# A change to a kernel

A Trainium2 kernel in Tile for eight cores. Each change is traced through the code before it is run; then its result is given, and at the end why.

## The inputs

From the reference program:

~~~python
D_MODEL = 1024
BATCH = 1
SEQ = 512
DEPTH = 2
CHUNK = 64
N_MIXERS = 2
EPS = 1e-6
SSD_EXPAND = 2
SSD_D_INNER = SSD_EXPAND * D_MODEL
SSD_HEAD_DIM = 64
SSD_N_HEADS = SSD_D_INNER // SSD_HEAD_DIM
SSD_N_GROUPS = 8
SSD_HEADS_PER_GROUP = SSD_N_HEADS // SSD_N_GROUPS
SSD_D_STATE = 128
SSD_CONV_W = 4
SSD_BC_DIM = SSD_N_GROUPS * SSD_D_STATE
SSD_CONV_DIM = SSD_D_INNER + 2 * SSD_BC_DIM
SSD_IN_DIM = SSD_D_INNER + SSD_CONV_DIM + SSD_N_HEADS
SC_WIDTH = D_MODEL
SC_CONV_W = 3
FFN_HIDDEN = 2816
FFN_CONV_W = 3
N_SSD_LAYERS = (DEPTH + 1) // 2
N_SC_LAYERS = DEPTH // 2
kernel_name = "hybrid_ssd_shortconv_convffn_sandwich"
_drawn_inputs = setup_float32
def setup_float32(seed: int = 0) -> dict:
    key = jax.random.key(0)
    ks = jax.random.split(key, 20)
    f32 = jnp.float32
    nrm = lambda k, shape, s: jax.random.normal(k, shape, f32) * s
    x = jax.random.normal(ks[0], (BATCH, SEQ, D_MODEL), f32)
    gains = lambda k: 1.0 + nrm(k, (DEPTH, D_MODEL), 0.02)
    dt0 = jnp.exp(jax.random.uniform(ks[8], (N_SSD_LAYERS, SSD_N_HEADS), f32,
                                     np.float32(np.log(1e-3)), np.float32(np.log(1e-1))))
    return {
        "x": x,
        "mix_pre_g": gains(ks[1]),
        "mix_post_g": gains(ks[2]),
        "ffn_pre_g": gains(ks[3]),
        "ffn_post_g": gains(ks[4]),
        "ssd_w_in": nrm(ks[5], (N_SSD_LAYERS, D_MODEL, SSD_IN_DIM), D_MODEL ** -0.5),
        "ssd_conv_w": nrm(ks[6], (N_SSD_LAYERS, SSD_CONV_W, SSD_CONV_DIM), SSD_CONV_W ** -0.5),
        "ssd_conv_b": nrm(ks[7], (N_SSD_LAYERS, SSD_CONV_DIM), 0.01),
        "ssd_dt_bias": dt0 + jnp.log(-jnp.expm1(-dt0)),
        "ssd_A_log": jnp.log(jax.random.uniform(ks[9], (N_SSD_LAYERS, SSD_N_HEADS), f32, 1.0, 16.0)),
        "ssd_D": 1.0 + nrm(ks[10], (N_SSD_LAYERS, SSD_N_HEADS), 0.1),
        "ssd_norm_w": 1.0 + nrm(ks[11], (N_SSD_LAYERS, SSD_D_INNER), 0.02),
        "ssd_w_out": nrm(ks[12], (N_SSD_LAYERS, SSD_D_INNER, D_MODEL), SSD_D_INNER ** -0.5),
        "sc_w_in": nrm(ks[13], (N_SC_LAYERS, D_MODEL, 3 * SC_WIDTH), D_MODEL ** -0.5),
        "sc_conv_w": nrm(ks[14], (N_SC_LAYERS, SC_CONV_W, SC_WIDTH), SC_CONV_W ** -0.5),
        "sc_w_out": nrm(ks[15], (N_SC_LAYERS, SC_WIDTH, D_MODEL), SC_WIDTH ** -0.5),
        "ffn_w_up": nrm(ks[16], (DEPTH, D_MODEL, 2 * FFN_HIDDEN), D_MODEL ** -0.5),
        "ffn_conv_w": nrm(ks[17], (DEPTH, FFN_CONV_W, FFN_HIDDEN), FFN_CONV_W ** -0.5),
        "ffn_conv_b": nrm(ks[18], (DEPTH, FFN_HIDDEN), 0.01),
        "ffn_w_down": nrm(ks[19], (DEPTH, FFN_HIDDEN, D_MODEL), FFN_HIDDEN ** -0.5),
    }
def setup_float32(seed=0):
    import zlib
    import numpy as np
    out = dict(_drawn_inputs(seed))
    spreads = {}
    factors = {'ffn_post_g': 3.155, 'ssd_conv_b': 3.454, 'ffn_conv_b': 6.286}
    for name, (base, spread) in spreads.items():
        noise = np.random.default_rng([zlib.crc32(name.encode()), seed]).standard_normal(out[name].shape)
        drawn = base * np.exp(spread * noise) if base else spread * noise
        out[name] = __import__('jax').numpy.asarray(drawn.astype(out[name].dtype))
    for name, factor in factors.items():
        out[name] = (out[name] * factor).astype(out[name].dtype)
    return out
def setup_inputs():
    return {k: jnp.asarray(v).astype(jnp.bfloat16) for k, v in setup_float32(0).items()}
~~~

## The kernel

This version passes the check below.

~~~python
import concourse.bass as bass
from concourse import mybir
from concourse.masks import make_identity
A = mybir.AluOpType
F = mybir.ActivationFunctionType
BF = mybir.dt.bfloat16
F32 = mybir.dt.float32
ALL = ("core_a", "core_b", "hbm")
RG = [list(range(8))]
EPS = 1e-6
NJ = 4
T = 128
D = 1024
def input_shard_spec():
    return {
        "ssd_w_out": (None, ALL, None),
        "ffn_w_down": (None, ALL, None),
        "sc_w_out": (None, ALL, None),
        "ssd_norm_w": (None, ALL),
        "sc_conv_w": (None, None, ALL),
        "ffn_conv_w": (None, None, ALL),
        "ffn_conv_b": (None, ALL),
        "ssd_dt_bias": (None, ALL),
        "ssd_A_log": (None, ALL),
        "ssd_D": (None, ALL),
    }
def kernel(tc, ins, outs):
    from contextlib import ExitStack
    with ExitStack() as ctx:
        _Kernel(tc, ins, outs, ctx).build()
class _Kernel:
    def __init__(self, tc, ins, outs, ctx):
        self.tc, self.nc, self.ins, self.out = tc, tc.nc, ins, outs[0]
        self.ctx = ctx
        pool = lambda name, bufs, **k: ctx.enter_context(tc.tile_pool(name=name, bufs=bufs, **k))
        self.const = pool("const", 1)
        self.work = pool("work", 2)
        self.small = pool("small", 2)
        self.ps = pool("ps", 2, space=bass.MemoryType.PSUM)
        self.ps1 = pool("ps1", 1, space=bass.MemoryType.PSUM)
    def c(self, name, shape, dt=BF):
        return self.const.tile(shape, dt, name=name)
    def w(self, tag, shape, dt=BF):
        return self.work.tile(shape, dt, name=tag, tag=tag)
    def s(self, tag, shape, dt=F32):
        return self.small.tile(shape, dt, name=tag, tag=tag)
    def p(self, tag, shape, dt=F32):
        return (self.ps if tag in ("u2", "dn") else self.ps1).tile(shape, dt, name="ps_" + tag, tag=tag)
    def constants(self):
        nc = self.nc
        self.ident = self.c("ident", [128, 128])
        make_identity(nc, self.ident[:])
        self.ident4 = self.c("ident4", [4, 4], F32)
        nc.vector.tensor_copy(self.ident4[:], self.ident[0:4, 0:4])
        self.tri = self.c("tri", [128, 128])
        nc.gpsimd.memset(self.tri[:], 1.0)
        nc.gpsimd.affine_select(out=self.tri[:], in_=self.tri[:], compare_op=A.is_ge, fill=0.0, base=0,
                                pattern=[[1, 128]], channel_multiplier=-1)
        self.ones = self.c("ones", [128, 128])
        nc.gpsimd.memset(self.ones[:], 1.0)
        self.epst = self.c("epst", [128, 1], F32)
        nc.vector.memset(self.epst[:], EPS)
        self.sel = self.c("sel", [128, 16])
        with nc.allow_low_precision("0/1 selection matrix, exact"):
            nc.vector.tensor_reduce(out=self.sel[:], in_=self.ident[:].rearrange("p (s t) -> p t s", s=8),
                                    axis=mybir.AxisListType.X, op=A.add)
        self.eps2 = self.c("eps2", [128, 1], F32)
        nc.vector.memset(self.eps2[:], EPS * EPS)
        self.sele = self.c("sele", [128, 16])
        nc.vector.tensor_scalar(self.sele[:], self.sel[:], EPS * D / 2048, None, A.mult)
        self.mask4 = self.c("mask4", [128, 4, 128])
        for h in range(4):
            nc.vector.tensor_scalar(self.mask4[:, h, :], self.tri[:], 30000.0, -30000.0, A.mult, A.add)
    def loads(self):
        nc, ins = self.nc, self.ins
        pid = nc.sync.partition_id()
        def ld(out, in_):
            return nc.sync.dma_start(out=out, in_=in_)
        later = self.later = []
        cw, cb = ins["ssd_conv_w"], ins["ssd_conv_b"]
        x = ins["x"]
        self.xo = self.c("xo", [64, D])
        xs = x[0].rearrange("(j t) d -> j t d", j=NJ)[:, bass.ds(pid * 16, 16), :]
        ld(self.xo[:], xs)
        self.pr0 = self.c("pr0", [2, D])
        ld(self.pr0[:], ins["mix_pre_g"][:, :])
        wi = ins["ssd_w_in"][0].rearrange("(k p) c -> p k c", p=128)
        self.wx = self.c("wx", [128, 8, 256])
        self.wb = self.c("wb", [128, 8, 128])
        self.wc = self.c("wc", [128, 8, 128])
        self.wz = self.c("wz", [128, 8, 256])
        self.wdt = self.c("wdt", [128, 8, 4])
        ld(self.wx[:], wi[:, :, bass.ds(pid * 256 + 2048, 256)])
        ld(self.wb[:], wi[:, :, bass.ds(pid * 128 + 4096, 128)])
        ld(self.wdt[:], wi[:, :, bass.ds(pid * 4 + 6144, 4)])
        ld(self.wc[:], wi[:, :, bass.ds(pid * 128 + 5120, 128)])
        self.hp = self.c("hp", [128, 3, 4])
        self.prow = self.c("prow", [32, D])
        prow = self.prow
        nc.vector.memset(prow[:], 0.0)
        self.brow = self.c("brow", [128, 512])
        nc.vector.memset(self.brow[:], 0.0)
        ld(self.hp[:, 0, :], ins["ssd_dt_bias"][0:1, :].to_broadcast([128, 4]))
        ld(self.hp[:, 1, :], ins["ssd_A_log"][0:1, :].to_broadcast([128, 4]))
        ld(self.brow[0:1, 0:256], cb[:, bass.ds(pid * 256, 256)])
        ld(self.brow[0:1, 256:384], cb[:, bass.ds(pid * 128 + 2048, 128)])
        ld(self.brow[0:1, 384:512], cb[:, bass.ds(pid * 128 + 3072, 128)])
        ld(self.hp[:, 2, :], ins["ssd_D"][0:1, :].to_broadcast([128, 4]))
        pa = nc.gpsimd.partition_id()
        la = lambda out, in_: nc.gpsimd.dma_start(out=out, in_=in_)
        la(prow[8:12, 0:256], cw[0, :, bass.ds(pa * 256, 256)])
        la(prow[8:12, 256:384], cw[0, :, bass.ds(pa * 128 + 2048, 128)])
        la(prow[8:12, 384:512], cw[0, :, bass.ds(pa * 128 + 3072, 128)])
        def add(out, in_):
            later.append(lambda: ld(out, in_))
        for k in (0, 4):
            add(self.wz[:, k:k + 4, :], wi[:, k:k + 4, bass.ds(pid * 256, 256)])
        add(prow[13:14, 0:256], ins["ssd_norm_w"][0:1, :])
        for i, n in enumerate(("mix_pre_g", "mix_post_g", "ffn_pre_g", "ffn_post_g")):
            add(prow[2 * i:2 * i + 2, :], ins[n][:, :])
        add(prow[14:17, 0:128], ins["sc_conv_w"][0, :, :])
        add(prow[17:23, 0:352], ins["ffn_conv_w"][:, :, :].rearrange("l t i -> (l t) i"))
        add(prow[23:25, 0:352], ins["ffn_conv_b"][:, :])
        self.wo = self.c("wo", [128, 2, D])
        for b in range(2):
            add(self.wo[:, b, :], ins["ssd_w_out"][0, b * 128:b * 128 + 128, :])
        self.wg, self.wv, self.wd = [], [], []
        self.wsc = self.c("wsc", [128, 8, 3, 128])
        self.wso = self.c("wso", [128, D])
        for l in range(2):
            up = ins["ffn_w_up"][l].rearrange("(k p) c -> p k c", p=128)
            dn = ins["ffn_w_down"][l]
            g = self.c(f"wg{l}", [128, 8, 384])
            v = self.c(f"wv{l}", [128, 8, 384])
            d = self.c(f"wd{l}", [128, 3, D])
            nc.gpsimd.memset(g[:, :, 352:384], 0.0)
            nc.gpsimd.memset(v[:, :, 352:384], 0.0)
            for t, o in ((g, 0), (v, 2816)):
                for k in range(0, 8, 2):
                    add(t[:, k:k + 2, 0:352], up[:, k:k + 2, bass.ds(pid * 352 + o, 352)])
            for b, n in enumerate((128, 128, 96)):
                add(d[0:n, b, :], dn[b * 128:b * 128 + n, :])
            self.wg.append(g)
            self.wv.append(v)
            self.wd.append(d)
            if l == 0:
                ws = ins["sc_w_in"][0].rearrange("(k p) c -> p k c", p=128)
                for i in range(3):
                    for k in (0, 4):
                        add(self.wsc[:, k:k + 4, i, :], ws[:, k:k + 4, bass.ds(pid * 128 + i * 1024, 128)])
                add(self.wso[:], ins["sc_w_out"][0])
    def fetch(self, n, after=True):
        for _ in range(n):
            if self.later:
                i = self.later.pop(0)()
                if after:
                    self.tc.add_manual_dep(
                        i.ins, self.mark.ins.name,
                        mybir.DependencyInfo(mybir.DependencyClass.Sync, mybir.DependencyReason.DATA),
                        reason="pace the weight loads")
    def own_tokens(self):
        nc = self.nc
        px = self.p("u1", [128, 8, 64], BF)
        for k in range(8):
            nc.tensor.transpose(px[:, k, :], self.xo[:, k * 128:(k + 1) * 128], self.ident[0:64, 0:64])
        sq = self.w("sgs", [128, 8, 64])
        nc.scalar.activation(sq[:], px[:], F.Square)
        ss = self.p("ch", [128, 64])[:]
        for k in range(8):
            nc.tensor.matmul(ss, self.ones[:], sq[:, k, :], start=k == 0, stop=k == 7)
        pg = self.p("u2", [128, 8, 2], BF)
        for k in range(8):
            nc.tensor.transpose(pg[:, k, :], self.pr0[:, k * 128:(k + 1) * 128], self.ident[0:2, 0:2])
        g0 = self.c("g0", [128, 8], F32)
        nc.vector.tensor_copy(g0[:], pg[:, :, 0])
        xg = self.w("sgl", [128, 8, 64], F32)
        nc.vector.tensor_tensor(xg[:], px[:], g0[:].unsqueeze(2).to_broadcast([128, 8, 64]), A.mult)
        r = self.rstd(ss, D, [128, 64], "r0")
        for j in range(NJ):
            ob = self.s(f"ob0{j}", [128, 8, 16], BF)
            t = slice(16 * j, 16 * j + 16)
            self.mark = nc.vector.tensor_tensor(ob[:], xg[:, :, t], r[:, t].unsqueeze(1).to_broadcast([128, 8, 16]), A.mult)
            self.gather(0, j, ob)
        self.res = []
        for j in range(NJ):
            q = self.c(f"res{j}", [128, 8, 16], F32)
            nc.vector.tensor_copy(q[:], px[:, :, 16 * j:16 * j + 16])
            self.res.append(q)
    def warm(self, n):
        scr = self.p("cv", [128, 512])
        for _ in range(n):
            self.nc.tensor.matmul(scr[:], self.ident[:], self.mask4[:].rearrange("p h l -> p (h l)"), start=True, stop=True)
    def conv_params(self):
        nc = self.nc
        pt = self.p("u2", [128, 4, 32], BF)
        for k in range(4):
            nc.tensor.transpose(pt[:, k, :], self.prow[:, k * 128:(k + 1) * 128], self.ident[0:32, 0:32])
        self.cwt = self.c("cwt", [128, 4, 4], F32)
        nc.vector.tensor_copy(self.cwt[:], pt[:, :, 8:12])
        self.dg = self.c("dg", [128, 16, 128])
        for b in range(4):
            for t in range(4):
                nc.vector.tensor_scalar(self.dg[:, 4 * b + t, :], self.ident[:], self.cwt[:, b, t:t + 1], None, A.mult)
    def params(self):
        nc = self.nc
        pt = self.p("u2", [128, 8, 32], BF)
        for k in range(8):
            nc.tensor.transpose(pt[:, k, :], self.prow[:, k * 128:(k + 1) * 128], self.ident[0:32, 0:32])
        self.prm = self.c("prm", [128, 8, 32], F32)
        nc.vector.tensor_copy(self.prm[:], pt[:])
        prm = self.prm
        self.g_post = [prm[:, :, 2], prm[:, :, 6], prm[:, :, 3], prm[:, :, 7]]
        self.g_next = [prm[:, :, 4], prm[:, :, 1], prm[:, :, 5], None]
        self.dch = self.c("dch", [128, 2], F32)
        hd = self.hp[:, 2, :].rearrange("p (b e) -> p e b", e=2)
        for e in range(2):
            nc.vector.tensor_copy(self.dch[64 * e:64 * e + 64, :], hd[64 * e:64 * e + 64, e, :])
        self.dgd = self.c("dgd", [128, 2, 128])
        for b in range(2):
            nc.vector.tensor_scalar(self.dgd[:, b, :], self.ident[:], self.dch[:, b:b + 1], None, A.mult)
        for b in range(2):
            nc.vector.tensor_scalar(self.wo[:, b, :], self.wo[:, b, :], prm[:, b, 13:14], None, A.mult)
    def rstd(self, ss, n, shape, tag, eps=None):
        nc = self.nc
        l = self.s(tag + "l", shape)
        nc.scalar.activation(l[:], ss, F.Ln, bias=(eps or self.epst)[:], scale=1.0 / n)
        r = self.s(tag + "r", shape)
        nc.scalar.activation(r[:], l[:], F.Exp, scale=-0.5)
        return r
    def gather(self, s, j, ob):
        cc, hr = self.cc, self.hr[s, j]
        sem = cc.sems[16 + s * NJ + j]
        inc = cc.remote_dma_broadcast_einops(hr[:], ob[:].rearrange("p k t -> p (k t)"), remote_sem=sem,
                                             repeat="R p f -> S p R f")
        cc.wait_inc(sem, inc, acquire=[hr[:]])
        hv = hr[:].rearrange("p r (k t) -> p r k t", k=8)
        self.h[s, j] = lambda k: hv[:, :, k, :]
    def dt_all(self):
        nc = self.nc
        nega = self.c("nega", [128, 4], F32)
        nc.scalar.activation(nega[:], self.hp[:, 1, :], F.Exp)
        nc.vector.tensor_scalar(nega[:], nega[:], -1.0, None, A.mult)
        pd = self.p("sm", [128, 3, 16])
        pdt = self.p("dn", [4, 512])
        for j in range(NJ):
            self.in_proj(pdt[:, j * T:(j + 1) * T], lambda k: self.wdt[:, k, :], self.h[0, j])
        dtt = self.c("dtt", [4, 512], F32)
        nc.scalar.copy(dtt[:], pdt[:])
        yield
        for j in range(NJ):
            nc.tensor.transpose(pd[:, 0, 4 * j:4 * j + 4], dtt[:, j * T:(j + 1) * T], self.ident4[:])
        b44 = lambda v: v.unsqueeze(1).to_broadcast([128, 4, 4])
        sh = [128, 4, 4]
        v = self.c("dtv", sh, F32)
        nc.vector.tensor_tensor(v[:], pd[:, 0, :].rearrange("p (j h) -> p j h", j=4), b44(self.hp[:, 0, :]), A.add)
        e = self.c("dte", sh, F32)
        nc.scalar.activation(e[:], v[:], F.Abs)
        nc.scalar.activation(e[:], e[:], F.Exp, scale=-1.0)
        nc.scalar.activation(e[:], e[:], F.Ln, bias=1.0)
        self.dt = self.c("dt", sh, F32)
        nc.vector.scalar_tensor_tensor(self.dt[:], v[:], 0.0, e[:], A.max, A.add)
        a = self.c("dta", sh, F32)
        nc.vector.tensor_tensor(a[:], self.dt[:], b44(nega[:]), A.mult)
        ab = self.c("dtab", [128, 2, 16])
        self.ab = ab
        af = a[:].rearrange("p j h -> p (j h)")
        nc.vector.tensor_copy(ab[:, 0, :], af)
        nc.vector.tensor_tensor(ab[:, 1, :], af, ab[:, 0, :], A.subtract)
        yield
        for i in range(2):
            nc.tensor.matmul(pd[:, 1, :], self.tri[:], ab[:, i, :], start=i == 0, stop=i == 1)
        for i in range(2):
            nc.tensor.matmul(pd[:, 2, :], self.ones[:], ab[:, i, :], start=i == 0, stop=i == 1)
        self.nacs = self.c("nacs", [128, 16], F32)
        nc.vector.tensor_scalar(self.nacs[:], pd[:, 1, :], -1.0, None, A.mult)
        self.dec = self.c("dec", [128, 16], F32)
        nc.vector.tensor_tensor(self.dec[:], pd[:, 2, :], self.nacs[:], A.add)
        nc.scalar.activation(self.dec[:], self.dec[:], F.Exp)
        self.etot = self.c("etot", [128, 16], F32)
        nc.scalar.activation(self.etot[:], pd[:, 2, :], F.Exp)
        yield
    def decay(self, j):
        nc, ab = self.nc, self.ab
        rb = self.p("u1", [128, 4, 128])
        for hd in range(4):
            for i in range(2):
                c = 4 * j + hd
                nc.tensor.matmul(rb[:, hd, :], ab[:, i, c:c + 1].to_broadcast([128, 128]), self.tri[:],
                                 start=hd == 0 and i == 0, stop=True, skip_group_check=True)
        et = None
        if j > 0:
            et = self.w("et", [128, 4, 128])
            nc.scalar.activation(et[:], rb[:], F.Exp)
            yield
        nc.tensor.matmul(rb[:].rearrange("p h l -> p (h l)"), self.ident[:],
                         self.mask4[:].rearrange("p h l -> p (h l)"), start=False, stop=True, skip_group_check=True)
        lt = self.w("lt", [128, 4, 128])
        for hd in range(4):
            nc.scalar.activation(lt[:, hd, :], rb[:, hd, :], F.Exp, bias=self.nacs[:, 4 * j + hd:4 * j + hd + 1])
        self.ssd[j] = (et, lt)
        yield
    def sigmoid(self, src, shape, tag):
        nc = self.nc
        n = shape[1]
        e = self.w("sge", [128, 4, 128])[:, 0:n, :]
        nc.scalar.activation(e, src, F.Exp, scale=-1.0)
        nc.vector.tensor_scalar(e, e, 1e18, None, A.min)
        l = self.w("sgl", [128, 4, 128], F32)[:, 0:n, :]
        nc.scalar.activation(l, e, F.Ln, bias=1.0)
        sg = self.w("sgs", [128, 4, 128])[:, 0:n, :]
        nc.scalar.activation(sg, l, F.Exp, scale=-1.0)
        return sg
    def conv(self, out, buf, src, taps, w, bias):
        nc = self.nc
        for b in range(src.shape[1]):
            nc.scalar.activation(out[:, b, :], src[:, b, :], F.Identity, scale=w(b, taps - 1),
                                 bias=0.0 if bias is None else bias(b))
        for b in range(src.shape[1]):
            for t in range(taps - 1):
                nc.vector.scalar_tensor_tensor(out[:, b, :], buf[:, b, t:t + T], w(b, t), out[:, b, :], A.mult, A.add)
    def padded(self, key, j, blocks, pad):
        nc = self.nc
        t = self.w(f"pad{key}", [128, blocks, pad + T])
        if j == 0:
            nc.gpsimd.memset(t[:, :, 0:pad], 0.0)
        else:
            nc.gpsimd.tensor_copy(t[:, :, 0:pad], self.prev[key][:, :, T:T + pad])
        self.prev[key] = t
        return t
    def in_proj(self, dst, wt, h):
        for k in range(8):
            self.mark = self.nc.tensor.matmul(dst, wt(k), h(k), start=k == 0, stop=k == 7)
    def ssd_x(self, j):
        nc = self.nc
        h = self.h[0, j]
        pa = self.p("u1", [128, 4, 128])
        for b, wt in enumerate((self.wx[:, :, 0:128], self.wx[:, :, 128:256], self.wb[:], self.wc[:])):
            self.in_proj(pa[:, b, :], lambda k: wt[:, k, :], h)
        xb = self.padded("ssd", j, 4, 3)
        nc.scalar.copy(xb[:, :, 3:], pa[:])
        self.mid[0, j] = {"xb": xb}
    def ssd_z(self, j):
        nc = self.nc
        pz = self.p("u2", [128, 2, 128])
        for b in range(2):
            self.in_proj(pz[:, b, :], lambda k: self.wz[:, k, b * 128:b * 128 + 128], self.h[0, j])
            if b == 0:
                yield
        zs = self.sigmoid(pz[:], [128, 2, 128], "sz")
        zg = self.w("zg", [128, 2, 128])
        nc.vector.tensor_tensor(zg[:], pz[:], zs, A.mult)
        self.mid[0, j]["zg"] = zg
        yield
    def ssd_conv(self, j):
        nc, xb = self.nc, self.mid[0, j]["xb"]
        cv = self.p("cv", [128, 4, 128])
        for b in range(4):
            for t in range(4):
                nc.tensor.matmul(cv[:, b, :], self.dg[:, 4 * b + t, :], xb[:, b, t:t + T], start=t == 0, stop=False)
            nc.tensor.matmul(cv[:, b, :], self.brow[:, b * 128:b * 128 + 128], self.ones[:], start=False, stop=True)
        sg = self.sigmoid(cv[:], [128, 4, 128], "sx")
        xs = self.w("xs", [128, 4, 128])
        nc.vector.tensor_tensor(xs[:], cv[:], sg, A.mult)
        self.mid[0, j]["xs"] = xs
    def ssd_b(self, j):
        nc, m = self.nc, self.mid[0, j]
        et, lt = self.ssd[j]
        xs = m["xs"]
        sm = m["sm"] = self.p("sm", [128, 400])
        cb = sm[:, 0:128]
        nc.tensor.matmul(cb, xs[:, 2, :], xs[:, 3, :], start=True, stop=True)
        tr = self.p("u2", [128, 3, 128], BF)
        for b in range(3):
            nc.tensor.transpose(tr[:, b, :], xs[:, b, :], self.ident[:])
        xdt = m["xdt"] = self.w("xdt", [128, 4, 64])
        nc.vector.tensor_tensor(xdt[:], tr[:, 0:2, :].rearrange("p b (e q) -> p (b e) q", e=2),
                                self.dt[:, j, :].unsqueeze(2).to_broadcast([128, 4, 64]), A.mult)
        pl = m["pl"] = self.w("pl", [128, 4, 128])
        nc.vector.tensor_tensor(pl[:], lt[:], cb.unsqueeze(1).to_broadcast([128, 4, 128]), A.mult)
        if j > 0:
            ct = m["ct"] = self.w("ct", [128, 4, 128])
            nc.vector.tensor_tensor(ct[:], et[:], xs[:, 3:4, :].to_broadcast([128, 4, 128]), A.mult)
        if 0 < j < NJ - 1:
            sd = m["sd"] = self.w("stated", [128, 4, 64], F32)
            nc.gpsimd.tensor_tensor(sd[:], self.state[:],
                                    self.etot[:, 4 * j:4 * j + 4].unsqueeze(2).to_broadcast([128, 4, 64]), A.mult)
        if j < NJ - 1:
            bt = m["bt"] = self.w("bt", [128, 128])
            nc.scalar.copy(bt[:], tr[:, 2, :])
            xdd = m["xdd"] = self.w("xdd", [128, 4, 64])
            nc.gpsimd.tensor_tensor(xdd[:], xdt[:], self.dec[:, 4 * j:4 * j + 4].unsqueeze(2).to_broadcast([128, 4, 64]),
                                    A.mult)
    def ssd_y(self, j):
        nc, m = self.nc, self.mid[0, j]
        xs, xdt, pl = m["xs"], m["xdt"], m["pl"]
        y = self.p("u2", [128, 2, 128])
        for b in range(2):
            nc.tensor.matmul(y[:, b, :], self.dgd[:, b, :], xs[:, b, :], start=b == 0, stop=False, skip_group_check=True)
        for hd in range(4):
            o = y[64 * (hd % 2):64 * (hd % 2) + 64, hd // 2, :]
            nc.tensor.matmul(o, xdt[:, hd, :], pl[:, hd, :], start=False, stop=j == 0, skip_group_check=True)
            if j > 0:
                nc.tensor.matmul(o, self.stateb[:, hd, :], m["ct"][:, hd, :], start=False, stop=True,
                                 skip_group_check=True)
        if j < NJ - 1:
            sn = m["sm"][:, 128:384].rearrange("p (h q) -> p h q", h=4)
            nc.tensor.matmul(m["sm"][:, 128:384], m["bt"][:], m["xdd"][:].rearrange("p h q -> p (h q)"), start=True,
                             stop=True)
            st = self.w("state", [128, 4, 64], F32)
            if j == 0:
                nc.vector.tensor_copy(st[:], sn)
            else:
                sd = m["sd"]
                nc.vector.tensor_tensor(st[:], sd[:], sn, A.add)
            sb = self.w("stateb", [128, 4, 64])
            nc.gpsimd.tensor_copy(sb[:], st[:])
            self.state, self.stateb = st, sb
        u = m["u"] = self.w("u", [128, 2, 128])
        nc.vector.tensor_tensor(u[:], y[:], m["zg"][:], A.mult)
        uq = m["uq"] = self.w("uq", [128, 2, 128])
        nc.vector.tensor_tensor(uq[:], u[:], u[:], A.mult)
    def ssd_o(self, j):
        nc, m = self.nc, self.mid[0, j]
        sp = m["sm"][:, 384:385]
        for b in range(2):
            nc.tensor.matmul(sp, m["uq"][:, b, :], self.ones[:, 0:1], start=b == 0, stop=b == 1)
        return self.down(0, j, [(m["u"][:, b, :], self.wo[:, b, :]) for b in range(2)], sp)
    def ffn_g(self, s, j):
        nc, l = self.nc, s // 2
        pg = self.p("u1", [128, 3, 128])
        for b in range(3):
            self.in_proj(pg[:, b, :], lambda k: self.wg[l][:, k, b * 128:b * 128 + 128], self.h[s, j])
        gb = self.padded(f"ffn{l}", j, 3, 2)
        nc.scalar.copy(gb[:, :, 2:], pg[:])
        cv = self.w("fcv", [128, 3, 128])
        self.conv(cv, gb, pg, 3, lambda b, t: self.prm[:, b, 17 + 3 * l + t:18 + 3 * l + t],
                  lambda b: self.prm[:, b, 23 + l:24 + l])
        self.mid[s, j] = {"cv": cv, "sg": self.sigmoid(cv[:], [128, 3, 128], "fs")}
    def ffn_v(self, s, j):
        nc, l, m = self.nc, s // 2, self.mid[s, j]
        pv = self.p("u2", [128, 3, 128])
        for b in range(3):
            self.in_proj(pv[:, b, :], lambda k: self.wv[l][:, k, b * 128:b * 128 + 128], self.h[s, j])
            if b == 1:
                yield
        gv = self.w("fgv", [128, 3, 128])
        nc.vector.tensor_tensor(gv[:], m["cv"][:], pv[:], A.mult)
        hid = m["hid"] = self.w("fhid", [128, 3, 128])
        nc.vector.tensor_tensor(hid[:], gv[:], m["sg"], A.mult)
        yield
    def ffn_d(self, s, j):
        hid, wd = self.mid[s, j]["hid"], self.wd[s // 2]
        return self.down(s, j, [(hid[0:n, b, :], wd[0:n, b, :]) for b, n in enumerate((128, 128, 96))])
    def sc_i(self, j):
        nc = self.nc
        pc = self.p("u1", [128, 128])
        self.in_proj(pc[:], lambda k: self.wsc[:, k, 1, :], self.h[2, j])
        gg = self.w("scg", [128, 128])
        nc.scalar.copy(gg[:], pc[:])
        ub = self.padded("sc", j, 1, 2)
        yield
        pv = self.p("cv", [128, 128])
        self.in_proj(pv[:], lambda k: self.wsc[:, k, 2, :], self.h[2, j])
        nc.vector.tensor_tensor(ub[:, 0, 2:], gg[:], pv[:], A.mult)
        cv = self.w("sccv", [128, 1, 128])
        self.conv(cv, ub, ub[:, :, 2:], 3, lambda b, t: self.prm[:, b, 14 + t:15 + t], None)
        self.mid[2, j] = cv
        yield
    def sc_g(self, j):
        nc = self.nc
        pb = self.p("u2", [128, 128])
        self.in_proj(pb[:], lambda k: self.wsc[:, k, 0, :], self.h[2, j])
        hid = self.w("schid", [128, 128])
        nc.vector.tensor_tensor(hid[:], self.mid[2, j][:, 0, :], pb[:], A.mult)
        self.mid[2, j] = hid
        yield
    def sc_d(self, j):
        return self.down(2, j, [(self.mid[2, j][:], self.wso[:])])
    def down(self, s, j, pairs, ssq=None):
        nc, cc = self.nc, self.cc
        extra = 8 if s == 0 else 0
        snd = self.w("snd", [128, D + 8])[:, 0:D + extra]
        for n in range(2):
            dn = self.p("dn", [128, 512])
            for b, (l, r) in enumerate(pairs):
                nc.tensor.matmul(dn[:], l, r[:, n * 512:n * 512 + 512], start=b == 0, stop=b == len(pairs) - 1)
            if n == 0:
                nc.scalar.copy(snd[:, 0:512], dn[:])
                yield
            else:
                nc.vector.tensor_copy(snd[:, 512:1024], dn[:])
        if ssq is not None:
            nc.vector.tensor_copy(snd[:, D:D + extra], ssq.to_broadcast([128, extra]))
        rv = self.rv[s, j]
        sem = cc.sems[s * NJ + j]
        inc = cc.remote_dma_broadcast_einops(rv[:], snd, remote_sem=sem, rearrange="R (S t) d -> S (R t) d",
                                             sizes={"S": 8, "R": 8})
        cc.wait_inc(sem, inc, acquire=[rv[:]])
        yield
    def chain(self, s, j):
        nc, cc = self.nc, self.cc
        rv = self.rv[s, j]
        ch = self.p("ch", [128, 10, 16])
        mt = ch[:, 0:8, :]
        st = ch[:, 8:10, :] if s == 0 else self.p("sm", [128, 2, 16])
        for k in range(8):
            nc.tensor.matmul(mt[:, k, :], rv[:, k * 128:k * 128 + 128], self.sel[:], start=True, stop=True)
        sq = self.s("csq", [128, 8, 16], BF)
        nc.scalar.activation(sq[:], mt, F.Square)
        mg = self.s("cmg", [128, 8, 16])
        bc = lambda g: g.unsqueeze(2).to_broadcast([128, 8, 16])
        rbc = lambda r: r[:].unsqueeze(1).to_broadcast([128, 8, 16])
        nc.vector.tensor_tensor(mg[:], mt, bc(self.g_post[s]), A.mult)
        yield
        for k in range(8):
            nc.tensor.matmul(st[:, 0, :], self.ones[:], sq[:, k, :], start=k == 0, stop=k == 7 and s > 0)
        if s == 0:
            nc.tensor.matmul(st[:, 0, :], rv[:, D:D + 1].to_broadcast([128, 128]), self.sele[:], start=False, stop=True)
        r1 = self.rstd(st[:, 0, :], D, [128, 16], "c1", self.eps2 if s == 0 else self.epst)
        nc.vector.tensor_tensor(mg[:], mg[:], rbc(r1), A.mult)
        res = self.res[j]
        if s < 3:
            nc.vector.tensor_tensor(res[:], res[:], mg[:], A.add)
            sq2 = self.s("csq2", [128, 8, 16], BF)
            nc.scalar.activation(sq2[:], res[:], F.Square)
            yield
            xg = self.s("cxg", [128, 8, 16])
            nc.gpsimd.tensor_tensor(xg[:], res[:], bc(self.g_next[s]), A.mult)
            for k in range(8):
                nc.tensor.matmul(st[:, 1, :], self.ones[:], sq2[:, k, :], start=k == 0, stop=k == 7)
            r2 = self.rstd(st[:, 1, :], D, [128, 16], "c2")
            ob = self.s("cob", [128, 8, 16], BF)
            nc.vector.tensor_tensor(ob[:], xg[:], rbc(r2), A.mult)
            self.gather(s + 1, j, ob)
        else:
            ob = self.s("cob", [128, 8, 16], BF)
            nc.vector.tensor_tensor(ob[:], res[:], mg[:], A.add)
            yield
            ot = self.w("snd", [128, D + 8])
            pos = [self.p(t, [16, 4, 128], BF) for t in ("cv", "sm")]
            for k in range(8):
                nc.tensor.transpose(pos[k // 4][:, k % 4, :], ob[:, k, :], self.ident[:])
            for i in range(2):
                src = ot[0:16, 512 * i:512 * i + 512]
                pin = pos[i][:].rearrange("p k t -> p (k t)")
                if i == 0:
                    nc.vector.tensor_copy(src, pin)
                else:
                    nc.scalar.copy(src, pin)
                q = 16 * (2 * j + i)
                dst = self.last[q:q + 16]
                sem = cc.sems[32 + 2 * j + i]
                inc = cc.remote_dma_broadcast_einops(dst, src, remote_sem=sem, repeat="R p f -> S p R f")
                cc.wait_inc(sem, inc, acquire=[dst])
                o = self.out[0, j * T:(j + 1) * T, 512 * i:512 * i + 512]
                nc.sync.dma_start(out=o.rearrange("(r p) d -> p r d", p=16), in_=dst)
        yield
    def front(self, n):
        s, j = divmod(n, NJ)
        if s == 0:
            return lambda: self.ssd_x(j), self.ssd_z(j), lambda: self.ssd_conv(j)
        if s == 2:
            return self.sc_i(j), self.sc_g(j), None
        return lambda: self.ffn_g(s, j), self.ffn_v(s, j), None
    def back(self, n):
        s, j = divmod(n, NJ)
        if s == 0:
            return lambda: self.ssd_b(j), lambda: self.ssd_y(j), lambda: self.ssd_o(j)
        return None, None, lambda: self.sc_d(j) if s == 2 else self.ffn_d(s, j)
    def build(self):
        nc, tc = self.nc, self.tc
        self.h, self.ssd, self.mid, self.prev = {}, {}, {}, {}
        nc.scalar.preload_act_table_set("natural_log_exp_and_others")
        self.constants()
        self.loads()
        self.rv, self.hr = {}, {}
        self.last = self.c("last", [128, 8, 512])
        for s in range(4):
            for j in range(NJ):
                self.rv[s, j] = self.c(f"rv{s}{j}", [128, D + (8 if s == 0 else 0)])
                self.hr[s, j] = self.c(f"hr{s}{j}", [128, 8, 128])
        shared = [t[:] for t in (*self.rv.values(), *self.hr.values(), self.last)]
        with tc.collective(replica_groups=RG, shared_outs=shared, sems=40) as cc:
            self.cc = cc
            with tc.manual_schedule(engines={mybir.EngineType.PE, mybir.EngineType.Pool}):
                self.order()
    def order(self):
        N = 4 * NJ
        tc = self.tc
        chains = {}
        def run(f):
            if f is not None:
                f()
        def step(n):
            if 0 <= n < N:
                if n not in chains:
                    chains[n] = self.chain(*divmod(n, NJ))
                with tc.high_priority(offset=400):
                    next(chains[n], None)
        self.own_tokens()
        self.fetch(2)
        self.warm(12)
        self.conv_params()
        dts = self.dt_all()
        z0 = self.ssd_z(0)
        self.ssd_x(0)
        next(dts)
        self.fetch(8)
        self.ssd_conv(0)
        next(dts)
        self.ssd_x(1)
        self.fetch(2)
        next(dts)
        next(self.decay(0))
        next(z0)
        next(z0)
        self.params()
        d = self.decay(1)
        next(d)
        next(d)
        for n in range(1, N + 3):
            f = self.front(n) if n < N else None
            b = self.back(n - 1) if n <= N else (None, None, None)
            if n >= N:
                for _ in (b[2]() if b[2] else ()):
                    pass
                step(n - 3)
                step(n - 2)
                step(n - 2)
            elif n // NJ == 2:
                next(f[0])
                self.fetch(1)
                step(n - 3)
                step(n - 2)
                for _ in b[2]():
                    pass
                step(n - 2)
                next(f[0], None)
                self.fetch(1)
                next(f[1], None)
            elif n <= NJ:
                if n > 1:
                    run(f[0])
                self.fetch(2)
                with tc.high_priority(offset=300):
                    run(b[0])
                next(f[1], None)
                step(n - 3)
                next(f[1], None)
                dec = self.decay(n + 1) if n < 3 else iter(())
                next(dec, None)
                with tc.high_priority(offset=300):
                    run(b[1])
                next(dec, None)
                step(n - 2)
                run(f[2])
                self.fetch(2)
                d = b[2]()
                next(d)
                step(n - 2)
                next(d)
            else:
                run(f[0])
                self.fetch(1)
                step(n - 3)
                next(f[1])
                step(n - 2)
                next(f[1])
                step(n - 2)
                self.fetch(1)
                for _ in b[2]():
                    pass
~~~

## The check

Each version is built for the chip and then run in the instruction-level simulator with its race detector on. The run must end, and the outputs must be finite and agree with the reference within bounds. A version can fail by a data race, a semaphore race, a deadlock, NaN or inf, wrong values, a read of memory that it has not written, or a refusal by the build. The simulator fills memory that was never written with NaN and refuses most reads of bytes that still belong to an earlier tile. Tile gives a tile its slot at its first write; tiles of one tag take their slots in the order in which the code first writes them, while other ready work may be reordered; a deadlock over slots is found when the kernel is built.

## Change 1, to the kernel above

~~~diff
--- before.py
+++ after.py
@@ -89,10 +89,10 @@
         self.wb = self.c("wb", [128, 8, 128])
         self.wc = self.c("wc", [128, 8, 128])
         self.wz = self.c("wz", [128, 8, 256])
-        self.wdt = self.c("wdt", [128, 8, 4])
+        self.wdt = self.c("wdt", [128, 8, 32])
         ld(self.wx[:], wi[:, :, bass.ds(pid * 256 + 2048, 256)])
+        ld(self.wdt[:], wi[:, :, 6144:6176])
         ld(self.wb[:], wi[:, :, bass.ds(pid * 128 + 4096, 128)])
-        ld(self.wdt[:], wi[:, :, bass.ds(pid * 4 + 6144, 4)])
         ld(self.wc[:], wi[:, :, bass.ds(pid * 128 + 5120, 128)])
         self.hp = self.c("hp", [128, 3, 4])
         self.prow = self.c("prow", [32, D])
@@ -176,18 +176,33 @@
         xg = self.w("sgl", [128, 8, 64], F32)
         nc.vector.tensor_tensor(xg[:], px[:], g0[:].unsqueeze(2).to_broadcast([128, 8, 64]), A.mult)
         r = self.rstd(ss, D, [128, 64], "r0")
+        obs = []
         for j in range(NJ):
             ob = self.s(f"ob0{j}", [128, 8, 16], BF)
             t = slice(16 * j, 16 * j + 16)
             self.mark = nc.vector.tensor_tensor(ob[:], xg[:, :, t], r[:, t].unsqueeze(1).to_broadcast([128, 8, 16]), A.mult)
-            self.gather(0, j, ob)
+            obs.append(ob)
+            if j < 2:
+                self.gather(0, j, ob)
+        pdt = self.p("sm", [16, 4, 32])
+        for j in range(NJ):
+            for k in range(8):
+                nc.tensor.matmul(pdt[:, j, :], obs[j][:, k, :], self.wdt[:, k, :], start=k == 0, stop=k == 7)
+        dsnd = self.c("dsnd", [16, 4, 32], F32)
+        nc.scalar.copy(dsnd[:], pdt[:])
+        cc, sem = self.cc, self.cc.sems[40]
+        inc = cc.remote_dma_broadcast_einops(self.dtr[:], dsnd[:], remote_sem=sem,
+                                             rearrange="R t j (S h) -> S (R t) j h", sizes={"S": 8, "R": 8})
+        cc.wait_inc(sem, inc, acquire=[self.dtr[:]])
+        for j in range(2, NJ):
+            self.gather(0, j, obs[j])
         self.res = []
         for j in range(NJ):
             q = self.c(f"res{j}", [128, 8, 16], F32)
             nc.vector.tensor_copy(q[:], px[:, :, 16 * j:16 * j + 16])
             self.res.append(q)
-    def warm(self, n):
-        scr = self.p("cv", [128, 512])
+    def warm(self, n, tag="cv"):
+        scr = self.p(tag, [128, 512])
         for _ in range(n):
             self.nc.tensor.matmul(scr[:], self.ident[:], self.mask4[:].rearrange("p h l -> p (h l)"), start=True, stop=True)
     def conv_params(self):
@@ -240,19 +255,10 @@
         nega = self.c("nega", [128, 4], F32)
         nc.scalar.activation(nega[:], self.hp[:, 1, :], F.Exp)
         nc.vector.tensor_scalar(nega[:], nega[:], -1.0, None, A.mult)
-        pd = self.p("sm", [128, 3, 16])
-        pdt = self.p("dn", [4, 512])
-        for j in range(NJ):
-            self.in_proj(pdt[:, j * T:(j + 1) * T], lambda k: self.wdt[:, k, :], self.h[0, j])
-        dtt = self.c("dtt", [4, 512], F32)
-        nc.scalar.copy(dtt[:], pdt[:])
-        yield
-        for j in range(NJ):
-            nc.tensor.transpose(pd[:, 0, 4 * j:4 * j + 4], dtt[:, j * T:(j + 1) * T], self.ident4[:])
         b44 = lambda v: v.unsqueeze(1).to_broadcast([128, 4, 4])
         sh = [128, 4, 4]
         v = self.c("dtv", sh, F32)
-        nc.vector.tensor_tensor(v[:], pd[:, 0, :].rearrange("p (j h) -> p j h", j=4), b44(self.hp[:, 0, :]), A.add)
+        nc.vector.tensor_tensor(v[:], self.dtr[:], b44(self.hp[:, 0, :]), A.add)
         e = self.c("dte", sh, F32)
         nc.scalar.activation(e[:], v[:], F.Abs)
         nc.scalar.activation(e[:], e[:], F.Exp, scale=-1.0)
@@ -261,27 +267,28 @@
         nc.vector.scalar_tensor_tensor(self.dt[:], v[:], 0.0, e[:], A.max, A.add)
         a = self.c("dta", sh, F32)
         nc.vector.tensor_tensor(a[:], self.dt[:], b44(nega[:]), A.mult)
-        ab = self.c("dtab", [128, 2, 16])
-        self.ab = ab
+        ab = self.ab = self.c("dtab", [128, 2, 16])
+        nab = self.nab = self.c("dtnab", [128, 2, 16])
         af = a[:].rearrange("p j h -> p (j h)")
         nc.vector.tensor_copy(ab[:, 0, :], af)
         nc.vector.tensor_tensor(ab[:, 1, :], af, ab[:, 0, :], A.subtract)
-        yield
+        nc.vector.tensor_scalar(nab[:], ab[:], -1.0, None, A.mult)
+        pd = self.p("sm", [128, 3, 16])
         for i in range(2):
             nc.tensor.matmul(pd[:, 1, :], self.tri[:], ab[:, i, :], start=i == 0, stop=i == 1)
         for i in range(2):
             nc.tensor.matmul(pd[:, 2, :], self.ones[:], ab[:, i, :], start=i == 0, stop=i == 1)
-        self.nacs = self.c("nacs", [128, 16], F32)
-        nc.vector.tensor_scalar(self.nacs[:], pd[:, 1, :], -1.0, None, A.mult)
+        nacs = self.c("nacs", [128, 16], F32)
+        nc.vector.tensor_scalar(nacs[:], pd[:, 1, :], -1.0, None, A.mult)
         self.dec = self.c("dec", [128, 16], F32)
-        nc.vector.tensor_tensor(self.dec[:], pd[:, 2, :], self.nacs[:], A.add)
+        nc.vector.tensor_tensor(self.dec[:], pd[:, 2, :], nacs[:], A.add)
         nc.scalar.activation(self.dec[:], self.dec[:], F.Exp)
         self.etot = self.c("etot", [128, 16], F32)
         nc.scalar.activation(self.etot[:], pd[:, 2, :], F.Exp)
-        yield
     def decay(self, j):
         nc, ab = self.nc, self.ab
-        rb = self.p("u1", [128, 4, 128])
+        rb = self.p("dn", [128, 4, 128])
+        flat = rb[:].rearrange("p h l -> p (h l)")
         for hd in range(4):
             for i in range(2):
                 c = 4 * j + hd
@@ -289,14 +296,16 @@
                                  start=hd == 0 and i == 0, stop=True, skip_group_check=True)
         et = None
         if j > 0:
-            et = self.w("et", [128, 4, 128])
+            et = self.c(f"et{j}", [128, 4, 128])
             nc.scalar.activation(et[:], rb[:], F.Exp)
-            yield
-        nc.tensor.matmul(rb[:].rearrange("p h l -> p (h l)"), self.ident[:],
-                         self.mask4[:].rearrange("p h l -> p (h l)"), start=False, stop=True, skip_group_check=True)
-        lt = self.w("lt", [128, 4, 128])
-        for hd in range(4):
-            nc.scalar.activation(lt[:, hd, :], rb[:, hd, :], F.Exp, bias=self.nacs[:, 4 * j + hd:4 * j + hd + 1])
+        yield
+        for i in range(2):
+            nc.tensor.matmul(flat, self.tri[:], self.nab[:, i, 4 * j:4 * j + 4].unsqueeze(2).to_broadcast([128, 4, 128]),
+                             start=False, stop=True, skip_group_check=True)
+        nc.tensor.matmul(flat, self.ident[:], self.mask4[:].rearrange("p h l -> p (h l)"), start=False, stop=True,
+                         skip_group_check=True)
+        lt = self.c(f"lt{j}", [128, 4, 128])
+        nc.scalar.activation(lt[:], rb[:], F.Exp)
         self.ssd[j] = (et, lt)
         yield
     def sigmoid(self, src, shape, tag):
@@ -338,7 +347,7 @@
             self.in_proj(pa[:, b, :], lambda k: wt[:, k, :], h)
         xb = self.padded("ssd", j, 4, 3)
         nc.scalar.copy(xb[:, :, 3:], pa[:])
-        self.mid[0, j] = {"xb": xb}
+        self.mid.setdefault((0, j), {})["xb"] = xb
     def ssd_z(self, j):
         nc = self.nc
         pz = self.p("u2", [128, 2, 128])
@@ -349,7 +358,7 @@
         zs = self.sigmoid(pz[:], [128, 2, 128], "sz")
         zg = self.w("zg", [128, 2, 128])
         nc.vector.tensor_tensor(zg[:], pz[:], zs, A.mult)
-        self.mid[0, j]["zg"] = zg
+        self.mid.setdefault((0, j), {})["zg"] = zg
         yield
     def ssd_conv(self, j):
         nc, xb = self.nc, self.mid[0, j]["xb"]
@@ -555,18 +564,6 @@
                 o = self.out[0, j * T:(j + 1) * T, 512 * i:512 * i + 512]
                 nc.sync.dma_start(out=o.rearrange("(r p) d -> p r d", p=16), in_=dst)
         yield
-    def front(self, n):
-        s, j = divmod(n, NJ)
-        if s == 0:
-            return lambda: self.ssd_x(j), self.ssd_z(j), lambda: self.ssd_conv(j)
-        if s == 2:
-            return self.sc_i(j), self.sc_g(j), None
-        return lambda: self.ffn_g(s, j), self.ffn_v(s, j), None
-    def back(self, n):
-        s, j = divmod(n, NJ)
-        if s == 0:
-            return lambda: self.ssd_b(j), lambda: self.ssd_y(j), lambda: self.ssd_o(j)
-        return None, None, lambda: self.sc_d(j) if s == 2 else self.ffn_d(s, j)
     def build(self):
         nc, tc = self.nc, self.tc
         self.h, self.ssd, self.mid, self.prev = {}, {}, {}, {}
@@ -579,94 +576,183 @@
             for j in range(NJ):
                 self.rv[s, j] = self.c(f"rv{s}{j}", [128, D + (8 if s == 0 else 0)])
                 self.hr[s, j] = self.c(f"hr{s}{j}", [128, 8, 128])
-        shared = [t[:] for t in (*self.rv.values(), *self.hr.values(), self.last)]
-        with tc.collective(replica_groups=RG, shared_outs=shared, sems=40) as cc:
+        self.dtr = self.c("dtr", [128, 4, 4], F32)
+        shared = [t[:] for t in (self.dtr, *self.rv.values(), *self.hr.values(), self.last)]
+        with tc.collective(replica_groups=RG, shared_outs=shared, sems=41) as cc:
             self.cc = cc
             with tc.manual_schedule(engines={mybir.EngineType.PE, mybir.EngineType.Pool}):
                 self.order()
     def order(self):
         N = 4 * NJ
         tc = self.tc
-        chains = {}
-        def run(f):
-            if f is not None:
-                f()
-        def step(n):
-            if 0 <= n < N:
-                if n not in chains:
-                    chains[n] = self.chain(*divmod(n, NJ))
-                with tc.high_priority(offset=400):
-                    next(chains[n], None)
+        chains, gens = {}, {}
+        def C(n):
+            if n not in chains:
+                chains[n] = self.chain(*divmod(n, NJ))
+            with tc.high_priority(offset=400):
+                next(chains[n])
+        def G(key, make):
+            if key not in gens:
+                gens[key] = make()
+            next(gens[key])
+        def F1(n):
+            s, j = divmod(n, NJ)
+            G(("f1", n), lambda: self.ssd_z(j) if s == 0 else self.sc_g(j) if s == 2 else self.ffn_v(s, j))
+        def F0(n):
+            s, j = divmod(n, NJ)
+            if s == 0:
+                self.ssd_x(j)
+            elif s == 2:
+                G(("f0", n), lambda: self.sc_i(j))
+            else:
+                self.ffn_g(s, j)
+        def O(n):
+            s, j = divmod(n, NJ)
+            G(("o", n), lambda: self.ssd_o(j) if s == 0 else self.sc_d(j) if s == 2 else self.ffn_d(s, j))
+        def DC(j):
+            G(("dc", j), lambda: self.decay(j))
+        def hot(f, j):
+            with tc.high_priority(offset=300):
+                f(j)
+        B = lambda j: hot(self.ssd_b, j)
+        Y = lambda j: hot(self.ssd_y, j)
+        V = self.ssd_conv
         self.own_tokens()
         self.fetch(2)
-        self.warm(12)
+        self.warm(6)
         self.conv_params()
-        dts = self.dt_all()
-        z0 = self.ssd_z(0)
-        self.ssd_x(0)
-        next(dts)
+        F0(0)
+        F0(1)
         self.fetch(8)
-        self.ssd_conv(0)
-        next(dts)
-        self.ssd_x(1)
-        self.fetch(2)
-        next(dts)
-        next(self.decay(0))
-        next(z0)
-        next(z0)
+        self.dt_all()
+        DC(0)
+        DC(0)
+        V(0)
+        DC(1)
+        self.fetch(2)
+        F1(0)
+        F1(0)
+        DC(1)
+        V(1)
+        DC(2)
+        F1(1)
+        F1(1)
+        self.fetch(2)
         self.params()
-        d = self.decay(1)
-        next(d)
-        next(d)
-        for n in range(1, N + 3):
-            f = self.front(n) if n < N else None
-            b = self.back(n - 1) if n <= N else (None, None, None)
-            if n >= N:
-                for _ in (b[2]() if b[2] else ()):
-                    pass
-                step(n - 3)
-                step(n - 2)
-                step(n - 2)
-            elif n // NJ == 2:
-                next(f[0])
-                self.fetch(1)
-                step(n - 3)
-                step(n - 2)
-                for _ in b[2]():
-                    pass
-                step(n - 2)
-                next(f[0], None)
-                self.fetch(1)
-                next(f[1], None)
-            elif n <= NJ:
-                if n > 1:
-                    run(f[0])
-                self.fetch(2)
-                with tc.high_priority(offset=300):
-                    run(b[0])
-                next(f[1], None)
-                step(n - 3)
-                next(f[1], None)
-                dec = self.decay(n + 1) if n < 3 else iter(())
-                next(dec, None)
-                with tc.high_priority(offset=300):
-                    run(b[1])
-                next(dec, None)
-                step(n - 2)
-                run(f[2])
-                self.fetch(2)
-                d = b[2]()
-                next(d)
-                step(n - 2)
-                next(d)
-            else:
-                run(f[0])
-                self.fetch(1)
-                step(n - 3)
-                next(f[1])
-                step(n - 2)
-                next(f[1])
-                step(n - 2)
-                self.fetch(1)
-                for _ in b[2]():
-                    pass
+        DC(2)
+        B(0)
+        DC(3)
+        F0(2)
+        DC(3)
+        Y(0)
+        self.fetch(2)
+        O(0)
+        O(0)
+        B(1)
+        F1(2)
+        F1(2)
+        Y(1)
+        self.fetch(2)
+        C(0)
+        V(2)
+        O(1)
+        C(0)
+        O(1)
+        F0(3)
+        self.fetch(2)
+        B(2)
+        F1(3)
+        C(0)
+        F1(3)
+        Y(2)
+        C(1)
+        self.fetch(2)
+        V(3)
+        O(2)
+        C(1)
+        O(2)
+        F0(4)
+        self.fetch(2)
+        B(3)
+        F1(4)
+        C(1)
+        F1(4)
+        Y(3)
+        C(2)
+        self.fetch(2)
+        O(3)
+        C(2)
+        O(3)
+        def ffn(n):
+            F0(n)
+            self.fetch(1)
+            C(n - 3)
+            F1(n)
+            C(n - 2)
+            F1(n)
+            C(n - 2)
+            self.fetch(1)
+            O(n - 1)
+            O(n - 1)
+        for n in (5, 6, 7):
+            ffn(n)
+        F0(8)
+        C(5)
+        F0(8)
+        F1(8)
+        O(7)
+        self.fetch(1)
+        O(7)
+        C(6)
+        F0(9)
+        C(6)
+        F0(9)
+        F1(9)
+        self.fetch(1)
+        O(8)
+        O(8)
+        C(7)
+        C(6)
+        C(7)
+        O(9)
+        O(9)
+        self.fetch(1)
+        C(8)
+        C(8)
+        C(7)
+        F0(10)
+        F0(10)
+        F1(10)
+        self.fetch(1)
+        C(9)
+        C(8)
+        C(9)
+        F0(11)
+        F0(11)
+        F1(11)
+        self.fetch(1)
+        O(10)
+        O(10)
+        C(9)
+        F0(12)
+        O(11)
+        O(11)
+        self.fetch(2)
+        F1(12)
+        C(10)
+        F1(12)
+        C(10)
+        for n in (13, 14, 15):
+            ffn(n)
+        C(13)
+        O(15)
+        O(15)
+        C(14)
+        C(14)
+        self.warm(3, "u1")
+        C(14)
+        self.warm(2, "u1")
+        C(15)
+        C(15)
+        self.warm(3, "u1")
+        C(15)
~~~

### Trace

1. Hunks in diff order.
 - `loads`: `wdt` grows to [128, 8, 32], takes columns 6144:6176, and is issued before `wb`.
 - `own_tokens`: the `obs` list; gathers 0 and 1, then `pdt` on PSUM tag `sm`, `dsnd` [16, 4, 32], a remote send into `dtr` on `sems[40]`, then gathers 2 and 3. `warm` gains a tag argument.
 - `dt_all`: no projection, transposes or yields; reads `dtr`; adds `nab`; `nacs` becomes local.
 - `decay`: PSUM tag `dn` instead of `u1`; `et{j}` and `lt{j}` become constants; the bias is replaced by `nab` matmuls; two yields for every j.
 - `ssd_x`, `ssd_z`: `setdefault`.
 - `front`, `back` removed. `build`: `dtr` shared, `sems=41`.
 - `order`: rewritten as an explicit list of generator steps. It touches tags `u1`, `u2`, `dn`, `cv`, `ch`, `sm` and the fetch counts.

2. `wdt` load. SSD_IN_DIM is 2048 + 4096 + 32 = 6176, so `wi[:, :, 6144:6176]` is in bounds and holds all 32 heads. The destination row is 8 × 32 bf16 = 512 bytes.

3. New projection. `nc.tensor.matmul(pdt[:, j, :], obs[j][:, k, :], self.wdt[:, k, :], start=k == 0, stop=k == 7)`: stationary [128, 16], moving [128, 32], output [16, 32]. Does the start of j = 1 damage j = 0? By the Trainium skill's page on PSUM, `first_mm` clears bits over the bank and the written quadrant, not data. The j = 0 group has already had its eighth matmul, so its sum remains. The row is 4 × 32 × 4 = 512 bytes, one bank.

4. Layout of the send. `"R t j (S h) -> S (R t) j h"` with S = R = 8, t = 16, h = 4 yields [128, 4, 4] per receiver, the shape of `dtr`. Tokens of chunk j held by core R are R·16 + t, by `bass.ds(pid * 16, 16)`. Heads S·4 + h match the old `pid * 4 + 6144`. `dtr` is received before its read: `cc.wait_inc(sem, inc, acquire=[self.dtr[:]])` precedes `dt_all`.

5. Semaphore indices. `s * NJ + j` covers 0–15, gathers 16–31, outputs `32 + 2 * j + i` 32–39, and the new one is 40. `sems=41` admits 40, and no other line uses it.

6. `decay` arithmetic. Previously exp(rb + mask + nacs), with nacs the negated cumulative sum per row. Now `self.tri` as stationary against the broadcast `nab` adds −Σ over positions up to the row, for both halves of `ab`: the same bias. Bits: the first matmul of head 0 has start, and later heads' columns find bits clear and overwrite. The later matmuls add to set bits. `et` reads before the mask is added in code order, and both engines depend through the tile, so the values agree.

7. `dn` has two slots. DC(0) opens and closes, then DC(1) opens, closes after F1(0), DC(2) closes after `params`, and DC(3) closes before O(0). At most one `rb` is open, so a slot is free.

8. Yield counts. `chain` has three yields on either branch. C(0) to C(15) are each called three times; for instance C(2) twice plus once in `ffn(5)`, and C(10) twice plus once in `ffn(13)`. `ssd_z`, `ffn_v`, `sc_i`, `down` and `decay` have two each; `sc_g` has one. The calls match, so no StopIteration appears.

9. Fetches against reads. The list holds 41 loads: `wz` 2, `prow` to 10, `wo` to 12, `wg0` to 16, `wv0` to 20, `wd0` to 23, `wsc` to 29, `wso` 30, `wg1` to 34, `wv1` to 38, `wd1` to 41. `params` comes at 14. F0(4) comes at 22, F0(8) at 32, F0(12) at 37, F1(12) at 39. The last: `ffn(13)` fetches 40 and 41 before O(12). Every read finds its load traced first.

10. Names before use. F0(9) needs `h[2, 1]`, set by the third C(5), which lies between the two F0(8). F0(10) needs the third C(6), F0(12) the third C(8), F0(13) the third C(9): all earlier in the list. Each C(n) first step follows two O(n).

11. Tag `sm` in the SSD part. One slot, since `p` gives `self.ps` only to `("u2", "dn")`. Does B(1) open before O(0) has read `sp`? The order is B(0), Y(0), O(0), O(0), B(1); likewise O(1), O(1), B(2) and so on. `pdt` and `pd` of `dt_all` come earlier and are read out directly. These tiles follow one another without overlap.

12. Tag `sm` in the chains. For s > 0, `st = ... self.p("sm", [128, 2, 16])`. Its first write is `nc.tensor.matmul(st[:, 0, :], ...)` in the second step; its last accesses are `nc.tensor.matmul(st[:, 1, :], ...)` and the `rstd` after it, in the third step. So from a chain's second step to its third the only `sm` slot is taken, and no other chain with s > 0 may do its second step in between. Mid-list walk:
 - C(6) second … C(7) first, C(6) third, C(7) second. Tile 6 is finished before tile 7 opens. C(7) first touches only `ch`, already read out.
 - C(7) second opens tile 7. Then O(9), O(9), C(8) first, C(8) second, C(7) third.

13. Does C(8) use `sm` as well? `divmod(8, 4)` is (2, 0), so s = 2 and it does; C(7) is s = 1, j = 3. C(8)'s second step writes `st[:, 0, :]` of tile 8 on PE, needing tile 7's release. That release needs all accessors of tile 7, among them the `st[:, 1, :]` matmuls of C(7)'s third step. Those are PE instructions written after C(8)'s second step.

14. Could the scheduler swap them? `tc.manual_schedule(engines={mybir.EngineType.PE, mybir.EngineType.Pool})` keeps PE in the written order, and `high_priority(offset=400)` covers both alike. The allocator cannot put tile 8 elsewhere: `ps1` has `bufs` 1 and all eight banks are in use (u2 and dn two each; u1, ch, cv, sm one each). The PE queue stops at C(8)'s `st` matmul, ahead of the matmul that would free the slot.

15. The neighbouring places. C(9) first, C(8) third, C(9) second has the sound order; C(9) third precedes C(10) second; `ffn` has C(n − 3) third before C(n − 2) second. Only the `C(8) C(8) C(7)` run crosses. In the old loop, `step(n - 3)` came before the second `step(n - 2)`.

16. Other tags: `xs` and `zg` of chunk 2 open after Y(0), and `padssd` of chunk 2 after V(0), so two slots suffice. SBUF growth is a few KiB, mostly `et{j}`/`lt{j}`, offset by dropped work tiles and `dtt`.

17. Weighing: the new `dt` path, indices and fetches hold. The cycle over the single `sm` slot, between C(8)'s second step and C(7)'s third, is fixed by the written PE order and does not depend on timing. The forecast is a slot deadlock, expected to be found when the kernel is built.

Verdict before the run: it deadlocks (chance of passing: 4 in 100).

### Result

The version deadlocked.

~~~text
concourse.bass_interp.DeadlockException: Deadlock detected!
Tile ps_sm_1859 (needed by I-1872, InstMatmult from kernel.py::525) is waiting for a slot of tag 'sm' of pool 'ps1' (bufs=1); all of that tag's slots are held by ps_sm_1801.
If the tiles on a line above must be live at the same time, raise bufs= for their tag or give some of them another tag.
Core 0, ins I-1873, InstMatmult from kernel.py::525 deadlocked waiting for instruction I-1872, InstMatmult from kernel.py::525 to start in instruction I-1873
Core 0, ins I-1874, InstMatmult from kernel.py::525 deadlocked waiting for instruction I-1873, InstMatmult from kernel.py::525 to start in instruction I-1874
Core 0, ins I-1881, InstActivation from kernel.py::241 deadlocked waiting for instruction I-1879, InstMatmult from kernel.py::525 to complete in instruction I-1881
Core 0, ins I-1883, InstActivation from kernel.py::243 deadlocked waiting for instruction I-1881, InstActivation from kernel.py::241 to complete in instruction I-1883
Core 0, ins I-1884, InstTensorTensor from kernel.py::529 deadlocked waiting for instruction I-1883, InstActivatio
~~~

## Trying a fix

Steps 12 to 15 found it: I-1872, the first of eight matmuls at line 525, is C(8)'s second step asking for ps_sm_1859, while ps_sm_1801 is C(7)'s tile. The third C(7) must precede the second C(8).

~~~diff
--- before.py
+++ after.py
@@ -719,6 +719,6 @@
         self.fetch(1)
         C(8)
+        C(7)
         C(8)
-        C(7)
         F0(10)
         F0(10)
~~~

C(7) now finishes with its `sm` tile before C(8) opens one. The first C(8) step needs only `ch`, whose earlier reads end in C(7)'s first step, and `cmg` has two slots for both chains. Call counts and fetches stay the same; every other chain pair closes `sm` in order. What remains is a fault hidden by the deadlock, such as a race or wrong values in the new `dtr` path; that looks unlikely. Chance of passing: 88 in 100.

The patched version passed the check.

The run confirms that with C(7)'s third step ahead of C(8)'s second the list builds, runs and passes the check, and that the deadlock hid no second fault the check finds; the patched version was not run on a chip. The patch cures the fault. It gives up only the early place of C(8)'s second step, and all other lines of the change stay. The printed list shows no further crossing to mend.

## Why change 1 failed

The deciding rule comes from code and message together: `self.ps1` has one buffer per tag, `manual_schedule` fixes the PE order, and a tile used on both sides of a `yield` keeps its slot across it. In the kernel before the change, `step(n - 3)`, a third step, always came before the second `step(n - 2)`.

On a chip. The build stops while the instructions are being ordered, so no program exists and nothing reaches a chip.

The trace in hindsight. The forecast was right, and by the true cause: steps 12 to 15 decided it. One statement is too wide. Step 12 says, for s > 0, that the last accesses are "`nc.tensor.matmul(st[:, 1, :], ...)` and the `rstd` after it, in the third step". That holds for s = 1 and 2; at s = 3 there is no `st[:, 1, :]`, so the last use is the second-step `rstd`. The step's conclusion that the `sm` slot stays taken from the second step to the third is therefore also limited to s = 1 and 2; at s = 3 the third step asks for an `sm` tile of its own through `pos`, which the step leaves out. Step 15's claim that "Only the `C(8) C(8) C(7)` run crosses" survives a recount of the list, and the patched version, which reorders that run alone, passed. The yield counts and the 41 loads recount correctly. The new `dt` path and the fetches passed as the change wrote them.

To carry over. When a change reorders the steps of generators under a fixed engine order, list for each single-buffer tag which tiles stay live across a yield, and check that no new tile of that tag is first written, on an engine of fixed order, ahead of work on that engine that the live tile's remaining uses are or wait for.
